# A change to a kernel

A Trainium2 kernel in Tile. Each change is traced through the code before it is run; then its result is given, and at the end why.

## The inputs

From the reference program:

~~~python
D_MODEL = 1024
BATCH = 1
SEQ = 256
DEPTH = 1
GRID_W = 64
CTX_LEN = 256
N_HEADS = 8
HEAD_DIM = 64
ATT_W = N_HEADS * HEAD_DIM
WIN_H = 8
WIN_W = 16
POOL_WINDOWS = (2, 4, 8, 16)
POOL_GROUPS = 4
POOL_DIM = 128
POOL_W = POOL_GROUPS * POOL_DIM
PROJ_W = 3 * ATT_W + POOL_W + 2 * D_MODEL
SPLIT_POINTS = (ATT_W, 2 * ATT_W, 3 * ATT_W, 3 * ATT_W + POOL_W, 3 * ATT_W + POOL_W + D_MODEL)
N_GROUPS = 4
EXPERTS_PER_GROUP = 8
N_EXPERTS = N_GROUPS * EXPERTS_PER_GROUP
TOP_K_EXPERT = 2
D_EXPERT = 512
N_MOD = 6
DEEPNORM_ALPHA = (2.0 * DEPTH) ** 0.25
DEEPNORM_BETA = (8.0 * DEPTH) ** -0.25
LN_EPS = 1e-5
NEG_INF = -1e30
kernel_name = "hybrid_natten_pool_hmoe_dit"
~~~

The reference program's inputs, by name, type and shape:

~~~text
x: float32 [1, 256, 1024]
c: float32 [1, 1024]
ctx: float32 [1, 256, 1024]
c_ctx: float32 [1024]
ln_in_g: float32 [1024]
ln_in_b: float32 [1024]
w_mod: float32 [1, 1024, 6144]
b_mod: float32 [1, 6144]
w_in: float32 [1, 1024, 4096]
rpb: float32 [1, 8, 15, 31]
w_pool_grp: float32 [1, 4, 128, 128]
pool_scale: float32 [1, 512]
w_attn_proj: float32 [1, 512, 1024]
w_pool_proj: float32 [1, 512, 1024]
w_out: float32 [1, 1024, 1024]
ln1_g: float32 [1, 1024]
ln1_b: float32 [1, 1024]
w_router_group: float32 [1, 1024, 4]
b_router_group: float32 [1, 4]
w_router_expert: float32 [1, 1024, 32]
b_router_expert: float32 [1, 32]
w_expert_gate: float32 [1, 32, 1024, 512]
w_expert_up: float32 [1, 32, 1024, 512]
w_expert_down: float32 [1, 32, 512, 1024]
ln2_g: float32 [1, 1024]
ln2_b: float32 [1, 1024]
~~~

## The kernel

This version passes the check below.

~~~python
from contextlib import ExitStack
import concourse.bass as bass
import concourse.tile as tile
from concourse import mybir
from concourse.bass import ds
from concourse._compat import with_exitstack
F32 = mybir.dt.float32
F32R = mybir.dt.float32r
BF = mybir.dt.bfloat16
I32 = mybir.dt.int32
AF = mybir.ActivationFunctionType
OP = mybir.AluOpType
AX = mybir.AxisListType
PSUM = bass.MemoryType.PSUM
D = 1024
KD = 8
T = 256
H = 8
NE = 32
FE = 512
CAP = 64
OV = 25
EG = 2
ALPHA = 2.0 ** 0.25
EPS = 1e-5
NEG = -1e30
WINS = (2, 4, 8, 16)
PIECES = (slice(0, 512), slice(512, 768), slice(768, 1024))
@with_exitstack
def block_kernel(ctx, tc, x, cx, cols, rows, gate_bias, bands, w_mod, w_in, bias, w_grp, w_attn, w_pool, w_out,
                 w_rg, w_re, b_r, w_gate, w_up, w_down, out):
    nc = tc.nc
    P = 128
    keep = ctx.enter_context(tc.tile_pool(name="keep", bufs=1))
    longs = ExitStack()
    N = longs.enter_context(tc.tile_pool(name="N", bufs=1))
    ring = ctx.enter_context(tc.tile_pool(name="ring", bufs=8, side="right"))
    ps = ctx.enter_context(tc.tile_pool(name="ps", bufs=1, space=PSUM))
    V = nc.vector
    def acc(name):
        return ps.tile([P, 512], F32, tag="acc", bufs=4, name=name)
    def two(name):
        return ps.tile([P, 512], F32, tag="two", bufs=2, name=name)
    def tmpb(name):
        return ps.tile([P, 512], F32, tag="tmp", bufs=2, name=name)
    def big(shape, name):
        return ring.tile(shape, F32, tag="big", name=name)
    def split(hi, lo, src, low=None):
        nc.scalar.copy(hi, src)
        (low or V).tensor_sub(lo, src, hi.bitcast(F32))
    def mm3(o, ws, i0, ms, j0, start, stop):
        for n, (a, b) in enumerate(((0, 0), (0, 1), (1, 0))):
            nc.tensor.matmul(o, lhsT=ws[a][i0], rhs=ms[b][j0], start=start and n == 0, stop=stop and n == 2,
                             skip_group_check=True)
    def flat(t):
        return t.rearrange("p a b -> p (a b)")
    ALL = slice(None)
    colt = keep.tile([P, 84], F32, name="colt")
    nc.sync.dma_start(colt, cols)
    G_IN, B_IN, B_SH, B_SC, C_LAT, C_CTX, L1G, L1B, B_SH2, B_SC2, P_SC = range(0, 88, 8)
    ident = keep.tile([P, P], F32, name="ident")
    nc.gpsimd.memset(ident, 1.0)
    nc.gpsimd.affine_select(ident, ident, pattern=[[1, P]], compare_op=OP.is_equal, fill=0.0, base=0,
                            channel_multiplier=-1)
    epst = keep.tile([P, 1], F32, name="epst")
    nc.gpsimd.memset(epst, EPS)
    selc = N.tile([P, 2], F32, name="selc")
    nc.gpsimd.tensor_add(selc, ident[:, 0:2], ident[:, 32:34])
    nc.gpsimd.tensor_add(selc, selc, ident[:, 64:66])
    nc.gpsimd.tensor_add(selc, selc, ident[:, 96:98])
    ones = N.tile([P, P], F32, name="ones")
    nc.gpsimd.memset(ones, 1.0)
    onesb = N.tile([P, P], BF, name="onesb")
    nc.gpsimd.memset(onesb, 1.0)
    before = N.tile([P, P], BF, name="before")
    nc.gpsimd.affine_select(before, onesb, pattern=[[1, P]], compare_op=OP.is_gt, fill=0.0, base=0,
                            channel_multiplier=-1)
    iota = keep.tile([P, CAP], F32, name="iota")
    nc.gpsimd.iota(iota, pattern=[[1, CAP]], base=1, channel_multiplier=0, allow_small_or_imprecise_dtypes=True)
    zeros = N.tile([P, 256], F32, name="zeros")
    nc.gpsimd.memset(zeros, 0.0)
    rev = N.tile([P, NE], F32, name="rev")
    nc.gpsimd.iota(rev, pattern=[[-1, NE]], base=NE, channel_multiplier=0, allow_small_or_imprecise_dtypes=True)
    hrow = [N.tile([P, D], F32, name=f"hrow{i}") for i in range(2)]
    g2b = keep.tile([P, D], F32, name="g2b")
    sil = N.tile([P, KD, 32], F32, name="sil")
    kv = keep.tile([P, 8, 512], F32, tag="k16", name="kv")
    kT, vr = kv[:, 0:4, :], kv[:, 4:8, :]
    xbs = ExitStack()
    XB = xbs.enter_context(tc.tile_pool(name="XB", bufs=2))
    wss = ExitStack()
    W = wss.enter_context(tc.tile_pool(name="W", bufs=4))
    xas = ExitStack()
    XA = xas.enter_context(tc.tile_pool(name="XA", bufs=2))
    gts = ExitStack()
    G = gts.enter_context(tc.tile_pool(name="G", bufs=1))
    atts = ExitStack()
    Q = atts.enter_context(tc.tile_pool(name="Q", bufs=1))
    S1 = atts.enter_context(tc.tile_pool(name="S1", bufs=2))
    ctxs = ExitStack()
    C = ctxs.enter_context(tc.tile_pool(name="C", bufs=2))
    def x4(X, name, dt=F32):
        return X.tile([P, D], dt, tag="x4", bufs=2, name=name)
    def moments(src, name):
        st = keep.tile([P, 2, 6], F32, tag="st", bufs=2, name=name + "st")
        for i in range(2):
            V.bn_stats(st[:, i, :], src[i])
        mv = keep.tile([P, 4], F32, tag="mv", bufs=4, name=name + "mv")
        V.bn_aggr(mv[:, 0:2], flat(st))
        nc.scalar.activation(mv[:, 2:3], mv[:, 1:2], AF.Sqrt, bias=epst, scale=1.0)
        V.reciprocal(mv[:, 3:4], mv[:, 2:3])
        return mv
    def halves(t):
        return [t[:, 512 * j:512 * j + 512] for j in range(2)]
    V.memset(sil, 0.0)
    for j, c0 in enumerate((C_LAT, C_CTX)):
        with tc.high_priority():
            nc.scalar.activation(sil[:, :, j], colt[:, c0:c0 + 8], AF.Silu)
    mu4 = N.tile([P, 4], F32, name="mu4")
    with tc.high_priority():
        nc.scalar.activation(mu4[:, 0:1], epst, AF.Sqrt)
    w_in_k = w_in.rearrange("(k p) f -> p k f", p=P)
    w_mod_k = w_mod.rearrange("(k p) f -> p k f", p=P)
    wqs, wms = {}, {}
    def load_mod(k):
        wms[k] = big([P, KD, 2, P], f"wm{k}")
        for s in range(2):
            nc.sync.dma_start(wms[k][:, :, s, :], w_mod_k[:, :, D * s + P * k:D * s + P * k + P])
    def load_qk(k):
        if k % 2 == 0:
            wqs[k] = wqs[k + 1] = big([P, 2, D], f"wq{k}")
        nc.sync.dma_start(wqs[k][:, k % 2, :], w_in_k[:, k, 0:D])
    xn = []
    load_mod(0)
    for i in range(4):
        t = x4((XA, XB)[i // 2], f"xn{i}")
        nc.sync.dma_start(t, (x if i < 2 else cx)[P * (i % 2):P * (i % 2) + P, :])
        xn.append(t)
    load_qk(0)
    def normalise(i):
        mv = moments(halves(xn[i]), f"x{i}")
        if i % 2:
            V.tensor_scalar(xn[i], xn[i], mv[:, 0:1], mv[:, 3:4], op0=OP.subtract, op1=OP.mult)
        else:
            V.scalar_tensor_tensor(mv[:, 2:3], mv[:, 0:1], -1.0, mv[:, 3:4], op0=OP.mult, op1=OP.mult)
            nc.scalar.activation(xn[i], xn[i], AF.Identity, bias=mv[:, 2:3], scale=mv[:, 3:4])
    def wsplit(src, name, low=None):
        hi = W.tile([P, 512], F32R, tag="whi", name=name + "h")
        lo = W.tile([P, 512], F32R, tag="wlo", name=name + "l")
        split(hi, lo, src, low)
        return hi, lo
    hL = G.tile([P, 2, KD, 256], F32R, name="hL")
    hC = C.tile([P, 2, KD, 256], F32R, bufs=1, name="hC")
    hTs = [(t[:, 0], t[:, 1]) for t in (hL, hC)]
    qa = [two(f"qa{i}") for i in range(2)]
    ka = [acc(f"ka{i}") for i in range(4)]
    bst = Q.tile([P, H, 6, 64], F32, name="bst")
    qT = Q.tile([P, 4, 256], F32, name="qT")
    def modulation(k):
        if k:
            load_mod(k)
            load_qk(k)
        wm = wms[k]
        pm = tmpb(f"pm{k}")
        for j in range(KD):
            g = j % 4
            nc.tensor.matmul(pm[32 * g:32 * g + 32, 0:256], lhsT=sil[:, j, :], rhs=wm[:, j], start=j < 4,
                             stop=j >= 4)
        pms = C.tile([P, 2, P], F32, tag="pms", name=f"pms{k}")
        V.tensor_copy(flat(pms), pm[:, 0:256])
        for s in range(2):
            nc.tensor.matmul(pm[:, 256 + 2 * s:258 + 2 * s], lhsT=pms[:, s, :], rhs=selc, start=True, stop=True)
        mc = C.tile([P, 2, 2], F32, tag="mc", name=f"mc{k}")
        V.tensor_scalar(mc[:, 0], pm[:, 256:258], colt[:, B_SH + k:B_SH + k + 1], None, op0=OP.add)
        V.tensor_scalar(mc[:, 1], pm[:, 258:260], colt[:, B_SC + k:B_SC + k + 1], 1.0, op0=OP.add, op1=OP.add)
        sc = C.tile([P, 2, 2], F32, tag="sc", name=f"sc{k}")
        V.scalar_tensor_tensor(sc[:, 0], mc[:, 1], colt[:, B_IN + k:B_IN + k + 1], mc[:, 0], op0=OP.mult,
                               op1=OP.add)
        V.tensor_scalar(sc[:, 1], mc[:, 1], colt[:, G_IN + k:G_IN + k + 1], None, op0=OP.mult)
        return sc
    def modulate(k, sc, js):
        pt = tmpb(f"pt{k}{js[0]}")
        hm = C.tile([P, 512], F32, tag="hm", name=f"hm{k}{js[0]}")
        for i in range(2 * js[0], 2 * js[-1] + 2):
            nc.tensor.transpose(pt[:, P * i:P * i + P], xn[i][:, P * k:P * k + P], ident)
        for j in js:
            hs = slice(256 * j, 256 * j + 256)
            V.tensor_scalar(hm[:, hs], pt[:, hs], sc[:, 1, j:j + 1], sc[:, 0, j:j + 1], op0=OP.mult, op1=OP.add)
            split(hTs[j][0][:, k, :], hTs[j][1][:, k, :], hm[:, hs])
    def queries_keys(k):
        ws = wsplit(wqs[k][:, k % 2, 0:512], f"wqs{k}")
        for m in range(4):
            mm3(qa[m // 2][:, 256 * (m % 2):256 * (m % 2) + 256], ws, (ALL, slice(P * m, P * m + P)),
                hTs[0], (ALL, k), k == 0 and m % 2 == 0, k == 7)
        ws = wsplit(wqs[k][:, k % 2, 512:1024], f"wks{k}")
        for m in range(4):
            for j in range(2):
                mm3(ka[m][:, 256 * j:256 * j + 256], ws, (ALL, slice(P * m, P * m + P)), hTs[j], (ALL, k),
                    k == 0 and j == 0, k == 7)
    sc0 = modulation(0)
    for i in range(2):
        normalise(i)
    modulate(0, sc0, (0,))
    for i in range(2, 4):
        normalise(i)
    modulate(0, sc0, (1,))
    for k in range(KD):
        if k + 1 < KD:
            modulate(k + 1, modulation(k + 1), (0, 1))
        queries_keys(k)
    for i in range(2):
        nc.scalar.activation(flat(qT[:, 2 * i:2 * i + 2, :]), qa[i], AF.Copy, scale=0.125)
    for m in range(4):
        V.tensor_copy(kT[:, m, :], ka[m])
    nc.sync.dma_start(bst, bias)
    for r in range(2):
        b = bst[64 * r:64 * r + 64]
        v = b[:, :, :, 0:48].rearrange("p h j c -> p (h j) c")
        nc.gpsimd.affine_select(v, v, pattern=[[0, 48], [1, 48]], compare_op=OP.is_ge, fill=NEG, base=8,
                                channel_multiplier=-1)
        v = b[:, :, :, 16:64].rearrange("p h j c -> p (h j) c")
        nc.gpsimd.affine_select(v, v, pattern=[[0, 48], [-1, 48]], compare_op=OP.is_ge, fill=NEG, base=7 - 16,
                                channel_multiplier=1)
    gin, bin_ = (N.tile([P, D], F32, tag=f"bc{i}", name=f"gb{i}") for i in range(2))
    for i, t in enumerate((gin, bin_)):
        nc.sync.dma_start(t, rows[:, D * i:D * i + D].to_broadcast([P, D]))
    for i in range(2):
        nc.gpsimd.tensor_mul(hrow[i], xn[i], gin)
        nc.gpsimd.tensor_add(hrow[i], hrow[i], bin_)
    G2c = keep.tile([P, KD], F32, name="G2c")
    B2c = keep.tile([P, KD], F32, name="B2c")
    shc = N.tile([P, KD], F32, name="shc")
    scc = N.tile([P, KD], F32, name="scc")
    gbias = N.tile([P, 2, 256], F32, name="gbias")
    for j in range(4):
        nc.sync.dma_start(gbias[32 * j:32 * j + 1], gate_bias[j:j + 1])
    sums = []
    def mod_sum(n, E=V):
        wm = big([P, KD, 256], f"wr{n}")
        nc.sync.dma_start(wm, w_mod_k[:, :, 2048 + 256 * n:2304 + 256 * n])
        ms = N.tile([P, 256], F32, tag="ms", bufs=2, name=f"ms{n}")
        if E is V:
            V.tensor_scalar(ms, wm[:, 0, :], sil[:, 0, 0:1], None, op0=OP.mult)
            for k in range(1, KD):
                V.scalar_tensor_tensor(ms, wm[:, k, :], sil[:, k, 0:1], ms, op0=OP.mult, op1=OP.add)
        else:
            E.tensor_mul(wm, wm, sil[:, :, 0:1].to_broadcast([P, KD, 256]))
            for h in (4, 2):
                E.tensor_add(wm[:, 0:h], wm[:, 0:h], wm[:, h:2 * h])
            E.tensor_add(ms, wm[:, 0], wm[:, 1])
        if n // 4 in (0, 3):
            p = 32 * (n % 4)
            E.tensor_add(ms[p:p + 1], ms[p:p + 1], gbias[p:p + 1, n // 12])
        sums.append((n, ms))
    def mod_use():
        if not sums:
            return
        n, ms = sums.pop(0)
        if n // 4 in (0, 3):
            pb = tmpb(f"pb{n}")[:, 0:256]
            nc.tensor.matmul(pb, lhsT=ones, rhs=ms, start=True, stop=True)
            nc.scalar.copy((g2b if n // 4 else g1b)[:, 256 * (n % 4):256 * (n % 4) + 256], pb)
            return
        pb = tmpb(f"pb{n}")[:, 0:2]
        for kk in range(2):
            nc.tensor.matmul(pb[:, kk:kk + 1], lhsT=ms.rearrange("q (p kk) -> q kk p", kk=2)[:, kk, :],
                             rhs=ones[:, 0:1], start=True, stop=True)
        c = slice(2 * (n % 4), 2 * (n % 4) + 2)
        def cc(base):
            return colt[:, base + 2 * (n % 4):base + 2 * (n % 4) + 2]
        if n // 4 == 1:
            V.tensor_add(shc[:, c], pb, cc(B_SH2))
        else:
            V.tensor_add(scc[:, c], pb, cc(B_SC2))
            V.scalar_tensor_tensor(G2c[:, c], scc[:, c], 1.0, cc(L1G), op0=OP.add, op1=OP.mult)
            V.scalar_tensor_tensor(B2c[:, c], scc[:, c], 1.0, cc(L1B), op0=OP.add, op1=OP.mult)
            V.tensor_add(B2c[:, c], B2c[:, c], shc[:, c])
    def scores(n):
        tt, h = n // 8, n % 8
        hr = slice(64 * (h % 2), 64 * (h % 2) + 64)
        s = two(f"s{n}")
        nc.tensor.matmul(s, lhsT=qT[hr, h // 2, P * tt:P * tt + P], rhs=kT[hr, h // 2, :], start=True, stop=True)
        sb = S1.tile([P, 512], F32, tag="sb", bufs=4, name=f"sb{n}")
        mx = S1.tile([P, 8], F32, tag="mx", bufs=6, name=f"mx{n}")
        V.tensor_tensor_reduce(sb[:, 0:256], s[:, 0:256], flat(bst[:, h, 2 - 2 * tt:6 - 2 * tt, :]), 1.0,
                               -3.0e38, OP.add, OP.max, mx[:, 0:1])
        V.tensor_tensor_reduce(sb[:, 256:512], s[:, 256:512], zeros, 1.0, mx[:, 0:1], OP.add, OP.max, mx[:, 1:2])
        V.tensor_scalar(mx[:, 2:3], mx[:, 1:2], -1.0, None, op0=OP.mult)
        nc.scalar.activation(sb, sb, AF.Exp, bias=mx[:, 2:3], scale=1.0, accum_out=mx[:, 3:4])
        V.reciprocal(mx[:, 4:5], mx[:, 3:4])
        V.tensor_scalar(sb, sb, mx[:, 4:5], None, op0=OP.mult)
        sbs[n] = sb
    def turn_p(n):
        sb = sbs.pop(n)
        pt = tmpb(f"ptt{n}")
        for j in range(4):
            nc.tensor.transpose(pt[:, P * j:P * j + P], sb[:, P * j:P * j + P], ident)
        t = S.tile([P, 4, P], F32, tag="pT", bufs=4, name=f"pT{n}")
        nc.scalar.copy(flat(t), pt)
        pTs[n] = t
    sbs, done = {}, [3]
    for n in range(done[0]):
        scores(n)
    g1b = N.tile([P, D], F32, tag="bc0", name="g1b")
    va = [acc(f"va{i}") for i in range(4)]
    for k in range(KD):
        if k % 4 == 0:
            wv = big([P, 4, 512], f"wv{k}")
            nc.sync.dma_start(wv, w_in_k[:, k:k + 4, 1024:1536])
        mod_use()
        if k % 2 == 1:
            mod_sum(k // 2)
        ws = wsplit(wv[:, k % 4, :], f"wvs{k}")
        for i in range(4):
            mm3(va[i], hTs[i // 2], (ALL, k, slice(P * (i % 2), P * (i % 2) + P)), ws, (ALL, ALL), k == 0, k == 7)
    mod_use()
    for i in range(4):
        nc.scalar.copy(vr[:, i, :], va[i])
    ctxs.close()
    scrs = ExitStack()
    S = scrs.enter_context(tc.tile_pool(name="S", bufs=2))
    yaT = [x4(XA, f"yaT{i}", F32R).rearrange("p (k t) -> p k t", k=4) for i in range(2)]
    pTs = {}
    for i in range(16):
        for n in range(done[0], min(i + 3, 16)):
            scores(n)
        done[0] = max(done[0], min(i + 3, 16))
        turn_p(i)
        if i % 2 == 0:
            continue
        tt, m = i // 8, i % 8 // 2
        ts = slice(P * tt, P * tt + P)
        if m == 0:
            mod_use()
        if m == 1:
            mod_sum(4 + tt, nc.gpsimd)
        po = tmpb(f"po{tt}{m}")
        for j in range(4):
            for r in range(2):
                nc.tensor.matmul(po[64 * r:64 * r + 64, 0:P],
                                 lhsT=vr[:, j, 128 * m + 64 * r:128 * m + 64 * r + 64], rhs=pTs[i - 1 + r][:, j, :],
                                 start=j == 0, stop=j == 3)
        split(yaT[0][:, m, ts], yaT[1][:, m, ts], po[:, 0:P])
    scrs.close()
    atts.close()
    B = gts.enter_context(tc.tile_pool(name="B", bufs=1))
    ring2 = ctx.enter_context(tc.tile_pool(name="ring2", bufs=4, side="right"))
    wpa = keep.tile([P, 4, D], F32, tag="k16", name="wpa")
    band = big([P, 4, 2, 256], "band")
    nc.sync.dma_start(band, bands)
    ur = B.tile([P, 2, 512], F32, name="ur")
    ua = [two(f"ua{i}") for i in range(2)]
    for k in range(KD):
        if k % 4 == 0:
            wu = big([P, 4, 512], f"wu{k}")
            nc.sync.dma_start(wu, w_in_k[:, k:k + 4, 1536:2048])
        mod_use()
        if k in (1, 4):
            mod_sum(6 + k // 4)
        ws = wsplit(wu[:, k % 4, :], f"wus{k}")
        for i in range(2):
            mm3(ua[i], hTs[0], (ALL, k, slice(P * i, P * i + P)), ws, (ALL, ALL), k == 0, k == 7)
    for i in range(2):
        nc.scalar.copy(ur[:, i, :], ua[i])
    wgt = B.tile([P, 4, P], F32, name="wgt")
    nc.sync.dma_start(wgt, w_grp.rearrange("g i o -> i g o"))
    ypT = [x4(XB, f"ypT{i}", F32R).rearrange("p (k t) -> p k t", k=4) for i in range(2)]
    for g in range(4):
        pp = tmpb(f"pp{g}")
        for i, t0, t1 in ((0, 0, 136), (1, 136, 256), (1, 120, 136)):
            nc.tensor.matmul(pp[:, t0:t1], lhsT=ur[:, i, P * g:P * g + P], rhs=band[:, g, i, t0:t1],
                             start=i == 0, stop=i == 1, skip_group_check=True)
        pd = B.tile([P, 256], F32, tag="pd", bufs=2, name=f"pd{g}")
        nc.scalar.copy(pd, pp[:, 0:256])
        pq = tmpb(f"pq{g}")
        nc.tensor.matmul(pq[:, 0:256], lhsT=wgt[:, g, :], rhs=pd, start=True, stop=True)
        py = B.tile([P, 256], F32, tag="pd", bufs=2, name=f"py{g}")
        nc.scalar.activation(py, pq[:, 0:256], AF.Copy, scale=colt[:, P_SC + g:P_SC + g + 1])
        split(ypT[0][:, g, :], ypT[1][:, g, :], py)
    sg = [ring2.tile([P, KD, 256], F32, tag="big2", name=f"sg{b}") for b in range(2)]
    for b in range(2):
        ga = [acc(f"ga{b}{i}") for i in range(4)]
        for k in range(KD):
            if k % 2 == 0:
                wg = big([P, 2, D], f"wg{b}{k}")
                nc.sync.dma_start(wg, w_in_k[:, k:k + 2, 2048 + D * b:2048 + D * b + D])
            for j in range(2):
                ws = wsplit(wg[:, k % 2, 512 * j:512 * j + 512], f"wgs{b}{k}{j}", nc.gpsimd if j > b else V)
                for m in range(4):
                    mm3(ga[2 * j + m // 2][:, 256 * (m % 2):256 * (m % 2) + 256], ws,
                        (ALL, slice(P * m, P * m + P)), hTs[0], (ALL, k), k == 0 and m % 2 == 0, k == 7)
            mod_use()
            if k in ((0, 2, 4, 6), (2, 5))[b]:
                mod_sum(8 + k // 2 if b == 0 else 12 + k // 4)
        for i in range(4):
            nc.scalar.activation(flat(sg[b][:, 2 * i:2 * i + 2, :]), ga[i], AF.Sigmoid)
    gts.close()
    ring3 = ctx.enter_context(tc.tile_pool(name="ring3", bufs=3, side="right"))
    for b, w in enumerate((w_attn, w_pool)):
        wk = w.rearrange("(k p) f -> p k f", p=P)
        pj = [acc(f"pj{b}{i}") for i in range(4)]
        for k in range(4):
            if k % 2 == 0:
                wp = big([P, 2, D], f"wp{b}{k}") if b else wpa[:, k:k + 2, :]
                nc.sync.dma_start(wp, wk[:, k:k + 2, :])
            for j in range(2):
                ws = wsplit(wp[:, k % 2, 512 * j:512 * j + 512], f"wps{b}{k}{j}")
                for m in range(4):
                    mm3(pj[2 * j + m // 2][:, 256 * (m % 2):256 * (m % 2) + 256], ws,
                        (ALL, slice(P * m, P * m + P)), (yaT, ypT)[b], (ALL, k),
                        k == 0 and m % 2 == 0, k == 3)
            mod_use()
            if k == 1:
                mod_sum(14 + b)
        if b == 0:
            xas.close()
            ring5 = ctx.enter_context(tc.tile_pool(name="ring5", bufs=1, side="right"))
        if b == 1:
            mT = keep.tile([P, 2, KD, 256], F32R, tag="k16", name="mT")
        for i in range(4):
            s = flat(sg[b][:, 2 * i:2 * i + 2, :])
            V.tensor_mul(s, pj[i], s)
            if b == 1:
                o = flat(sg[0][:, 2 * i:2 * i + 2, :])
                nc.gpsimd.tensor_add(o, o, s)
                split(flat(mT[:, 0, 2 * i:2 * i + 2, :]), flat(mT[:, 1, 2 * i:2 * i + 2, :]), o)
    rw = N.tile([P, D], F32, tag="bc1", name="rw")
    wr, GW, BW = (rw[:, 288 * i:288 * i + 288].rearrange("p (k e) -> p k e", k=KD) for i in range(3))
    wr4 = wr.rearrange("p (a b) e -> p a b e", a=4)
    for w, e in ((w_rg, slice(0, 4)), (w_re, slice(4, 36))):
        for a in range(4):
            nc.sync.dma_start(wr4[:, a, :, e], w.rearrange("(a p b) e -> a p b e", a=4, b=2)[a])
    V.tensor_mul(GW, wr, G2c.unsqueeze(2).to_broadcast([P, KD, 36]))
    V.tensor_mul(BW, wr, B2c.unsqueeze(2).to_broadcast([P, KD, 36]))
    gb = N.tile([P, 72], F32, name="gb")
    for i, t in enumerate((GW, BW)):
        V.tensor_reduce(gb[:, 36 * i:36 * i + 36], t.rearrange("p k e -> p e k"), axis=AX.X, op=OP.add)
    brow = N.tile([1, 36], F32, name="brow")
    nc.sync.dma_start(brow, b_r)
    V.tensor_add(gb[0:1, 36:72], gb[0:1, 36:72], brow)
    pgb = tmpb("pgb")[:, 0:72]
    nc.tensor.matmul(pgb, lhsT=ones, rhs=gb, start=True, stop=True)
    gbs = N.tile([P, 72], F32, name="gbs")
    V.tensor_copy(gbs, pgb)
    w_out_k = w_out.rearrange("(k p) f -> p k f", p=P)
    pls = [two(f"pl{i}") for i in range(2)]
    rT = [x4(XB, f"rT{j}").rearrange("p (k t) -> p k t", k=4) for j in range(2)]
    mT2 = (mT[:, 0], mT[:, 1])
    rst = [N.tile([P, 2, 6], F32, name=f"rst{i}") for i in range(2)]
    def logits(j, i):
        for k in range(4):
            nc.tensor.matmul(pls[i][:, 0:36], lhsT=rT[j][:, k, P * i:P * i + P], rhs=GW[:, 4 * j + k, :],
                             start=j == 0 and k == 0, stop=j == 1 and k == 3)
    for j in range(2):
        cs = slice(512 * j, 512 * j + 512)
        oa = [acc(f"oa{i}{j}") for i in range(2)]
        todo = []
        for k in range(KD):
            if k % 4 == 0:
                wo = big([P, 4, 512], f"wo{j}{k}")
                nc.sync.dma_start(wo, w_out_k[:, k:k + 4, cs])
            nc.gpsimd.tensor_mul(wo[:, k % 4, :], wo[:, k % 4, :], g1b[:, cs])
            ws = wsplit(wo[:, k % 4, :], f"wos{j}{k}")
            if k < 4:
                for i in range(2):
                    mm3(oa[i], mT2, (ALL, k, slice(P * i, P * i + P)), ws, (ALL, ALL), k == 0, False)
            else:
                todo.append((k, ws))
        for i in range(2):
            ts = slice(P * i, P * i + P)
            for k, ws in todo:
                mm3(oa[i], mT2, (ALL, k, ts), ws, (ALL, ALL), False, k == 7)
            h = hrow[i][:, cs]
            V.scalar_tensor_tensor(h, h, ALPHA, oa[i], op0=OP.mult, op1=OP.add)
            V.bn_stats(rst[i][:, j, :], h)
            pt = tmpb(f"pth{i}{j}")
            hv = h.rearrange("p (a q b) -> p a b q", a=2, b=2)
            for k in range(4):
                nc.tensor.transpose(pt[:, P * k:P * k + P], hv[:, k // 2, k % 2, :], ident)
            nc.scalar.copy(rT[j][:, :, ts], pt.rearrange("p (a b) -> p a b", a=4))
        if j == 0:
            for i in range(2):
                logits(0, i)
    wss.close()
    ring4 = ctx.enter_context(tc.tile_pool(name="ring4", bufs=2, side="right"))
    mvs = []
    for i in range(2):
        logits(1, i)
    xbs.close()
    ring6 = ctx.enter_context(tc.tile_pool(name="ring6", bufs=1, side="right"))
    lg = N.tile([P, 2, 36], F32, name="lg")
    hx = keep.tile([P, 2, 2, KD, P], F32R, tag="k16", name="hx")
    for i in range(2):
        mv = N.tile([P, 5], F32, name=f"rmv{i}")
        V.bn_aggr(mv[:, 0:2], flat(rst[i]))
        nc.scalar.activation(mv[:, 2:3], mv[:, 1:2], AF.Sqrt, bias=epst, scale=1.0)
        V.reciprocal(mv[:, 3:4], mv[:, 2:3])
        V.tensor_scalar(mv[:, 4:5], mv[:, 3:4], -1.0, None, op0=OP.mult)
        mvs.append(mv)
    for i in range(2):
        V.scalar_tensor_tensor(lg[:, i, :], gbs[:, 0:36], mvs[i][:, 0:1], pls[i][:, 0:36], op0=OP.mult, op1=OP.subtract)
        V.scalar_tensor_tensor(lg[:, i, :], lg[:, i, :], mvs[i][:, 4:5], gbs[:, 36:72], op0=OP.mult, op1=OP.add)
    for i in range(2):
        hv = [hx[:, a, i].rearrange("p (a b) q -> p a b q", a=4) for a in range(2)]
        z = N.tile([P, D], F32, tag=f"bc{i}", name=f"z{i}")
        V.tensor_tensor(mvs[i][:, 2:3], mvs[i][:, 0:1], mvs[i][:, 4:5], op=OP.mult)
        for o, v in ((hv[0], hrow[i].rearrange("p (a q b) -> p a b q", a=4, b=2)), (z, hrow[i])):
            nc.scalar.activation(o, v, AF.Identity, bias=mvs[i][:, 2:3], scale=mvs[i][:, 3:4])
        nc.gpsimd.tensor_sub(hv[1], z.rearrange("p (a q b) -> p a b q", a=4, b=2), hv[0].bitcast(F32))
    def rt(shape, name):
        return N.tile(shape, F32, name=name)
    def kt(shape, name):
        return keep.tile(shape, F32, name=name)
    def bc(a, n):
        return a.unsqueeze(2).to_broadcast([P, 2, n])
    def ttr(o, a, b, op, m):
        V.tensor_tensor_reduce(o, a, b, 1.0, -3.0e38, op, OP.max, m)
    warm = two("warm")
    for _ in range(3):
        nc.tensor.matmul(warm[0:36], lhsT=lg[:, 1, :], rhs=hrow[1][:, 0:512], start=True, stop=True)
    gm = rt([P, 2], "gm")
    V.tensor_reduce(gm, lg[:, :, 0:4], axis=AX.X, op=OP.max)
    g4 = rt([P, 2, 4], "g4")
    gx = rt([P, 2], "gx")
    V.tensor_tensor(g4, lg[:, :, 0:4], bc(gm, 4), op=OP.is_equal)
    for i in range(2):
        ttr(g4[:, i], g4[:, i], rev[:, NE - 4:NE], OP.mult, gx[:, i:i + 1])
    for i in range(2):
        V.tensor_scalar(g4[:, i], g4[:, i], gx[:, i:i + 1], -3.0e38, op0=OP.not_equal, op1=OP.mult)
    se = [rt([P, 2, NE], f"se{j}") for j in range(2)]
    mm = rt([P, 2, 2], "mm")
    for i in range(2):
        ttr(se[0][:, i].rearrange("p (g e) -> p g e", g=4), lg[:, i, 4:36].rearrange("p (g e) -> p g e", g=4),
            g4[:, i, :].unsqueeze(2).to_broadcast([P, 4, 8]), OP.add, mm[:, i, 0:1])
    eq = [rt([P, 2, NE], f"eq{j}") for j in range(2)]
    oh = [kt([P, 2, NE], f"oh{j}") for j in range(2)]
    ox = rt([P, 2, 2], "ox")
    asg = N.tile([P, 2, NE], BF, name="asg")
    for j in range(2):
        V.tensor_tensor(eq[j], se[j], bc(mm[:, :, j], NE), op=OP.is_equal)
        for i in range(2):
            ttr(eq[j][:, i], eq[j][:, i], rev, OP.mult, ox[:, i, j:j + 1])
        for i in range(2):
            if j == 0:
                V.tensor_scalar(oh[0][:, i], eq[0][:, i], ox[:, i, 0:1], -3.0e38, op0=OP.is_equal, op1=OP.mult)
            else:
                V.scalar_tensor_tensor(asg[:, i], eq[1][:, i], ox[:, i, 1:2], oh[0][:, i], op0=OP.is_equal,
                                       op1=OP.add)
        if j == 0:
            for i in range(2):
                ttr(se[1][:, i], se[0][:, i], oh[0][:, i], OP.add, mm[:, i, 1:2])
            for i in range(2):
                V.tensor_scalar(oh[0][:, i], eq[0][:, i], ox[:, i, 0:1], None, op0=OP.is_equal)
    for i in range(2):
        V.tensor_scalar(oh[1][:, i], eq[1][:, i], ox[:, i, 1:2], None, op0=OP.is_equal)
    E = nc.gpsimd
    ge = kt([P, 2, 4], "ge")
    E.tensor_sub(ge, lg[:, :, 0:4], bc(gm, 4))
    nc.scalar.activation(ge, ge, AF.Exp)
    gs = kt([P, 2, 2], "gs")
    E.tensor_add(gs, ge[:, :, 0:2], ge[:, :, 2:4])
    E.tensor_add(gs[:, :, 0], gs[:, :, 0], gs[:, :, 1])
    ee = kt([P, 2], "ee")
    E.tensor_sub(ee, mm[:, :, 1], mm[:, :, 0])
    nc.scalar.activation(ee, ee, AF.Exp)
    dn = kt([P, 2], "dn")
    E.tensor_mul(dn, ee, gs[:, :, 0])
    E.tensor_add(dn, dn, gs[:, :, 0])
    pw = kt([P, 2, 2], "pw")
    V.reciprocal(pw[:, :, 0], dn)
    E.tensor_mul(pw[:, :, 1], pw[:, :, 0], ee)
    comb = keep.tile([P, 2, NE], F32, name="comb")
    E.tensor_mul(comb, oh[0], bc(pw[:, :, 0], NE))
    E.tensor_mul(oh[1], oh[1], bc(pw[:, :, 1], NE))
    E.tensor_add(comb, comb, oh[1])
    pos = keep.tile([P, 2, NE], F32, name="pos")
    for i in range(2):
        pl = tmpb(f"pc_{i}")
        if i == 1:
            nc.tensor.matmul(pl[:, 0:NE], lhsT=onesb, rhs=asg[:, 0, :], start=True, stop=False)
        nc.tensor.matmul(pl[:, 0:NE], lhsT=before, rhs=asg[:, i, :], start=i == 0, stop=True)
        V.scalar_tensor_tensor(pos[:, i, :], pl[:, 0:NE], 1.0, asg[:, i, :], op0=OP.add, op1=OP.mult)
    pl = tmpb("pcnt")
    for i in range(2):
        nc.tensor.matmul(pl[:, 0:NE], lhsT=onesb, rhs=asg[:, i, :], start=i == 0, stop=i == 1)
    cnt = keep.tile([P, 1], I32, name="cnt")
    V.tensor_reduce(cnt, pl[:, 0:NE], axis=AX.X, op=OP.max)
    longs.close()
    M = ctx.enter_context(tc.tile_pool(name="M", bufs=2))
    ring7 = ctx.enter_context(tc.tile_pool(name="ring7", bufs=1, side="right"))
    pinned = [True]
    def pin(ins):
        return tc.keep_in_program_order(ins) if pinned[0] else ins
    def mm(*a, **k):
        return pin(nc.tensor.matmul(*a, **k))
    def tr(*a):
        return pin(nc.tensor.transpose(*a))
    def dispatch(n, posv, combv, io, tag):
        w = n * CAP
        OH = keep.tile([P, 2, EG * CAP], F32R, tag="OH", name="OH" + tag)[:, :, 0:w]
        OG = M.tile([P, 2, w], F32, tag="OG", name="OG" + tag)
        for i in range(2):
            o = OH[:, i, :].rearrange("p (e s) -> p e s", e=n)
            V.tensor_tensor(o, io.unsqueeze(1).to_broadcast([P, n, CAP]),
                            posv[:, i, :].unsqueeze(2).to_broadcast([P, n, CAP]), op=OP.is_equal)
        for i in range(2):
            o = OH[:, i, :].rearrange("p (e s) -> p e s", e=n)
            V.tensor_tensor(OG[:, i, :].rearrange("p (e s) -> p e s", e=n), o.bitcast(F32),
                            combv[:, i, :].unsqueeze(2).to_broadcast([P, n, CAP]), op=OP.mult)
        xg = M.tile([P, KD, w], F32, tag="xg", name="xg" + tag)
        def step(k2):
            pd = tmpb("pd" + tag + str(k2))
            for kk in range(2):
                k = 2 * k2 + kk
                for a in range(4):
                    mm(pd[:, w * kk:w * kk + w], lhsT=hx[:, a % 2, a // 2, k, :],
                                     rhs=OH[:, a // 2, :], start=a == 0, stop=a == 3)
                src = pd[:, w * kk:w * kk + w]
                if kk:
                    nc.scalar.activation(xg[:, k, :], src, AF.Identity, bias=B2c[:, k:k + 1], scale=G2c[:, k:k + 1])
                else:
                    V.tensor_scalar(xg[:, k, :], src, G2c[:, k:k + 1], B2c[:, k:k + 1], op0=OP.mult, op1=OP.add)
        return xg, OG, step
    def gate_up(xg, c0, wgu, tag, mid=None):
        gu = two("gu" + tag).rearrange("p (a b) -> p a b", a=2)
        for k in range(KD):
            if mid:
                mid(k)
            w = wgu(k)
            for f in range(2):
                mm(gu[64 * f:64 * f + 64], lhsT=xg[:, k, c0:c0 + CAP],
                                 rhs=w[:, :, 256 * f:256 * f + 256], start=k == 0, stop=k == 7)
        si = M.tile([P, 256], F32, tag="si", bufs=1, name="si" + tag)
        nc.scalar.activation(si, gu[:, 0, :], AF.Silu)
        V.tensor_mul(si, gu[:, 1, :], si)
        return si
    def turn(si, tag):
        pt = tmpb("pat" + tag)
        for m in range(2):
            tr(pt[:, P * m:P * m + P], si[:, P * m:P * m + P], ident)
        aT = M.tile([P, 2, 2, CAP], F32, tag="aT", bufs=2, name="aT" + tag)
        nc.scalar.copy(aT.rearrange("p a b c -> p (a b c)"), pt[:, 0:256])
        return aT
    def down(aT, wd, ypt, par, tag, part=None):
        y = tmpb("y" + tag) if part is None else part[0]
        for f in range(4) if part is None else part[1]:
            w = wd(f)
            for d in range(2):
                mm(y[64 * d:64 * d + 64], lhsT=aT[:, f % 2, f // 2, :],
                                 rhs=w[:, 512 * d:512 * d + 512], start=f == 0, stop=f == 3)
        if f != 3:
            return
        yp = ypt()
        for d in range(2):
            V.tensor_mul(yp[64 * par:64 * par + 64, 512 * d:512 * d + 512], y[64 * d:64 * d + 64],
                         g2b[64 * d:64 * d + 64, 512 * d:512 * d + 512])
        return yp
    def spread_back(OG, c0, n, tag):
        po = tmpb("pot" + tag)
        for i in range(2):
            tr(po[0:n, P * i:P * i + P], OG[:, i, c0:c0 + n], ident)
        OT = M.tile([P, 256], F32, tag="OT", bufs=1, name="OT" + tag)
        V.tensor_copy(OT[0:n], po[0:n, 0:256])
        return OT
    r1, r2, r3, r4 = (ring, "big"), (ring2, "big2"), (ring3, "big3"), (ring4, "big4")
    order = [r2] * 2 + [r3] * 3 + [r1] * 4 + [r2] * 2 + [r1] * 4 + [r4] * 2 + [(ring6, "big6"), (ring7, "big7")]
    order.insert(5, (ring5, "big5"))
    slot = [0]
    def wtile(shape, name):
        r, t = order[slot[0] % 20]
        slot[0] += 1
        return r.tile(shape, F32, tag=t, name=name)
    def load_gate_up(e, between=None):
        ts = []
        for q in range(4):
            if between and q == 3:
                between()
            t = wtile([P, 2, 2, 512], f"wgu{e}_{q}")
            for s, w in enumerate((w_gate, w_up)):
                nc.sync.dma_start(t[:, s], w[e].rearrange("(a p b) f -> a p b f", a=4, b=2)[q])
            ts.append(t)
        return lambda k: ts[k // 2][:, :, k % 2, :]
    def load_down(e):
        ts = []
        for q in range(2):
            t = wtile([P, 2, D], f"wd{e}_{q}")
            wk = w_down[e].rearrange("(k p) f -> p k f", p=P)
            for c in PIECES if e == NE - 1 and q == 1 else (ALL,):
                nc.sync.dma_start(t[:, :, c], wk[:, 2 * q:2 * q + 2, c])
            ts.append(t)
        return lambda f: ts[f // 2][:, f % 2, :]
    ya = [[acc(f"ya{i}{d}") for d in range(2)] for i in range(2)]
    def group(e0, n):
        es = slice(e0, e0 + n)
        return dispatch(n, pos[:, :, es], comb[:, :, es], iota, f"d{e0}")
    def overflow():
        with tc.For_i(0, NE, 1) as ev:
            pe = M.tile([P, 2, 2], F32, tag="pe", bufs=1, name="pe")
            V.tensor_copy(pe[:, 0, :].unsqueeze(2), pos[:, :, ds(ev, 1)])
            V.tensor_copy(pe[:, 1, :].unsqueeze(2), comb[:, :, ds(ev, 1)])
            def wgu(k):
                t = M.tile([P, 2, 512], F32, tag="yp", bufs=1, name=f"owg{k}")
                for s, w in enumerate((w_gate, w_up)):
                    nc.gpsimd.dma_start(t[:, s:s + 1, :],
                                      w[ds(ev, 1)].rearrange("o (a p b) f -> p (o a) b f", a=4, b=2)[:, k // 2, k % 2:k % 2 + 1, :])
                return t
            def wd(f):
                t = M.tile([P, 1, D], F32, tag="yp", bufs=1, name=f"owd{f}")
                nc.gpsimd.dma_start(t, w_down[ds(ev, 1)].rearrange("o (k p) f -> p (o k) f", p=P)[:, f:f + 1, :])
                return t[:, 0, :]
            for b in range(1, T // CAP):
                io = M.tile([P, CAP], F32, tag="io", bufs=1, name=f"io{b}")
                V.tensor_scalar(io, iota, float(CAP * b), None, op0=OP.add)
                xg, OG, step = dispatch(1, pe[:, 0, :].unsqueeze(2), pe[:, 1, :].unsqueeze(2), io, f"o{b}")
                si = gate_up(xg, 0, wgu, f"o{b}", lambda k: k % 2 or step(k // 2))
                yp = down(turn(si, f"o{b}"), wd, lambda: M.tile([P, D], F32, tag="yp", bufs=1, name=f"ypo{b}"), 0, f"o{b}")
                OT = spread_back(OG, 0, CAP, f"o{b}")
                for i in range(2):
                    for d in range(2):
                        cs = slice(512 * d, 512 * d + 512)
                        po = tmpb(f"po{b}{i}{d}")
                        mm(po, lhsT=OT[0:CAP, P * i:P * i + P], rhs=yp[0:CAP, cs], start=True,
                                         stop=True)
                        V.tensor_add(res[:, i, cs], res[:, i, cs], po)
    def two_rows(i, name):
        r, t = wtile([P, 2, D], name + "r"), wtile([P, 2, D], name)
        nc.sync.dma_start(r[0:1], rows[:, D * i:D * i + 2 * D])
        for j in range(2):
            for d in range(2):
                c = slice(512 * d, 512 * d + 512)
                nc.gpsimd.partition_broadcast(t[:, j, c], r[0:1, j, c])
        return t
    def first_residual():
        r = wtile([P, 2, D], "res")
        l1 = two_rows(2, "l1")
        for i in range(2):
            o = r[:, i]
            a, b = (hx[:, j, i].rearrange("p (a b) q -> p a b q", a=4).bitcast(F32) for j in range(2))
            V.tensor_add(o.rearrange("p (a q b) -> p a b q", a=4, b=2), a, b)
            V.scalar_tensor_tensor(o, o, ALPHA, l1[:, 0], op0=OP.mult, op1=OP.mult)
            V.scalar_tensor_tensor(o, l1[:, 1], ALPHA, o, op0=OP.mult, op1=OP.add)
        return r
    loaded, groups, acts, outs = {}, {}, {}, {}
    def last_two(e):
        wds = [[], []]
        def ld(i, q):
            t = wtile([P, 2, D], f"wd{e + i}_{q}")
            wk = w_down[e + i].rearrange("(k p) f -> p k f", p=P)
            for c in PIECES if i and q else (ALL,):
                nc.sync.dma_start(t[:, :, c], wk[:, 2 * q:2 * q + 2, c])
            wds[i].append(t)
        gus = [load_gate_up(e), load_gate_up(e + 1, lambda: ld(0, 0))]
        for i, q in ((0, 1), (1, 0), (1, 1)):
            ld(i, q)
        loaded[e], loaded[e + 1] = ((gus[i], lambda f, ts=wds[i]: ts[f // 2][:, f % 2, :]) for i in range(2))
    def load_ahead(e):
        if e < NE - 2:
            loaded[e] = (load_gate_up(e), load_down(e))
        elif e == NE - 2:
            last_two(e)
    def finish(e, part=None):
        if e % 2 == 0 and e // 2 not in outs:
            OG = groups[e // 2][1]
            outs[e // 2] = (spread_back(OG, 0, 2 * CAP, f"e{e}"), M.tile([P, D], F32, tag="yp", bufs=1, name=f"yp{e}"))
        yp = outs[e // 2][1]
        down(acts[e], loaded[e][1], lambda: yp, e % 2, f"e{e}", part)
    def gather_pair(g):
        OT, yp = outs[g]
        for i in range(2):
            for d in range(2):
                mm(ya[i][d], lhsT=OT[:, P * i:P * i + P], rhs=yp[:, 512 * d:512 * d + 512],
                                 start=g == 0, stop=False)
    load_ahead(0)
    load_ahead(1)
    groups[0] = group(0, EG)
    acts_in = {}
    def ahead(g):
        if g not in groups:
            groups[g] = group(EG * g, EG)
            for k2 in range(4):
                groups[g][2](k2)
    for e in range(NE):
        if e == OV - 1:
            res = first_residual()
        load_ahead(e + 2)
        if e == NE - 4:
            l2 = two_rows(4, "l2")
        ahead(e // 2)
        def mid(k):
            if e == 0 and k % 2 == 0:
                groups[0][2](k // 2)
            if e == NE - 1 and k == 1:
                acts[e - 1] = turn(acts_in.pop(e - 1), f"e{e - 1}")
            if e == NE - 1 and k == 6:
                finish(e - 1, (y30, (0, 1)))
        if e == NE - 1:
            y30 = tmpb(f"ye{e - 1}")
        si = gate_up(groups[e // 2][0], CAP * (e % 2), loaded[e][0], f"e{e}", mid)
        if e == NE - 2:
            gather_pair(e // 2 - 1)
            acts_in[e] = si
        elif e == NE - 1:
            finish(e - 1, (y30, (2, 3)))
            acts[e] = turn(si, f"e{e}")
        else:
            if e % 2 == 0 and e and e != OV + 1:
                gather_pair(e // 2 - 1)
            if e % 2 == 1 and e != OV:
                ahead(e // 2 + 1)
            acts[e] = turn(si, f"e{e}")
            finish(e)
            if e == OV:
                gather_pair(e // 2)
        if e == OV:
            most = nc.values_load(cnt[0:1, 0:1], min_val=0, max_val=T)
            with tc.If(most > CAP):
                pinned[0] = False
                overflow()
                pinned[0] = True
        if e == OV + 1:
            for i in range(2):
                for d in range(2):
                    mm(ya[i][d], lhsT=ident, rhs=res[:, i, 512 * d:512 * d + 512], start=False,
                                     stop=False)
    aT = acts[NE - 1]
    wd = loaded[NE - 1][1]
    OT, yp = outs[NE // 2 - 1]
    ys = [t(f"yl{n}") for n, t in enumerate((two, two, tmpb))]
    def piece(n, fs):
        c, y = PIECES[n], ys[n]
        w = (c.stop - c.start) // 2
        for f in fs:
            for d in range(2):
                mm(y[64 * d:64 * d + 64, 0:w], lhsT=aT[:, f % 2, f // 2, :],
                                 rhs=wd(f)[:, c.start + w * d:c.start + w * d + w], start=f == 0, stop=f == 3)
        if fs[-1] == 3:
            for d in range(2):
                o = slice(c.start + w * d, c.start + w * d + w)
                V.tensor_mul(yp[64:128, o], y[64 * d:64 * d + 64, 0:w], g2b[64 * d:64 * d + 64, o])
    def gather(n):
        c = PIECES[n]
        for i in range(2):
            mm(ya[i][c.start // 512][:, c.start % 512:c.start % 512 + c.stop - c.start],
                             lhsT=OT[:, P * i:P * i + P], rhs=yp[:, c], start=False, stop=n != 1)
    for n in range(3):
        piece(n, (0, 1))
    for n in range(3):
        piece(n, (2, 3))
        if n:
            gather(n - 1)
    gather(2)
    l2g, l2b = l2[:, 0], l2[:, 1]
    fx = tc.keep_in_program_order
    fin = keep.tile([P, 2, D], F32, tag="k16", name="fin")
    mvs = []
    for i in range(2):
        st = M.tile([P, 4, 6], F32, name=f"fst{i}", bufs=1)
        for j in range(4):
            V.bn_stats(st[:, j, :], ya[i][j // 2][:, 256 * (j % 2):256 * (j % 2) + 256])
        mv = M.tile([P, 5], F32, name=f"fmv{i}", bufs=1)
        V.bn_aggr(mv[:, 0:2], flat(st))
        nc.scalar.activation(mv[:, 2:3], mv[:, 1:2], AF.Sqrt, bias=epst, scale=1.0)
        V.reciprocal(mv[:, 3:4], mv[:, 2:3])
        mvs.append(mv)
    for i in range(2):
        for d in range(2):
            cs = slice(512 * d, 512 * d + 512)
            f = fin[:, i, cs]
            fx(V.scalar_tensor_tensor(f, ya[i][d], mvs[i][:, 0:1], l2g[:, cs], op0=OP.subtract, op1=OP.mult))
            if i == 0:
                nc.scalar.activation(f, f, AF.Copy, scale=mvs[i][:, 3:4])
                fx(nc.gpsimd.tensor_add(f, f, l2b[:, cs]))
            else:
                fx(V.scalar_tensor_tensor(f, f, mvs[i][:, 3:4], l2b[:, cs], op0=OP.mult, op1=OP.add))
            fx(nc.sync.dma_start(out[P * i:P * i + P, cs], f))
def kernel(**inputs):
    import numpy as np
    import concourse.bacc as bacc
    from concourse.bass_utils import run_bass_kernel_spmd as run
    a = {k: np.asarray(v) for k, v in inputs.items()}
    def col(v):
        return np.asarray(v).reshape(-1, 128).T
    def pair(v):
        return np.asarray(v).reshape(4, 128, 2).transpose(1, 0, 2).reshape(128, 8)
    b_mod = a["b_mod"][0]
    arrays = {}
    arrays["x"] = a["x"][0]
    arrays["ctx"] = a["ctx"][0]
    arrays["cols"] = np.concatenate(
        [col(a["ln_in_g"]), col(a["ln_in_b"]), col(b_mod[0:1024]), col(b_mod[1024:2048]), col(a["c"][0]),
         col(a["c_ctx"]), pair(a["ln1_g"][0]), pair(a["ln1_b"][0]), pair(b_mod[3072:4096]), pair(b_mod[4096:5120]),
         col(a["pool_scale"][0])], axis=1)
    arrays["rows"] = np.concatenate(
        [a["ln_in_g"], a["ln_in_b"], a["ln1_g"][0], a["ln1_b"][0], a["ln2_g"][0], a["ln2_b"][0]])[None]
    arrays["gate_bias"] = np.stack([b_mod[2048:3072].reshape(4, 256), b_mod[5120:6144].reshape(4, 256)], axis=1)
    s, t = np.arange(256)[:, None], np.arange(256)[None, :]
    bands = []
    for w in WINS:
        lo, hi = np.maximum(t - w // 2, 0), np.minimum(t + w // 2, 256)
        bands.append(((s >= lo) & (s < hi)) / np.float32(hi - lo) - (s == t))
    arrays["bands"] = np.stack(bands).astype(np.float32).reshape(4, 2, 128, 256).transpose(2, 0, 1, 3)
    arrays["w_mod"] = a["w_mod"][0]
    arrays["w_in"] = a["w_in"][0]
    qc = np.arange(64)
    col_off = np.clip(qc[None, :] - qc[:, None], -15, 15) + 15
    row_off = np.arange(6)[None, :] + 5 - np.arange(2)[:, None]
    rpb = a["rpb"][0]
    bias = rpb[:, row_off[:, :, None, None], col_off[None, None]]
    arrays["bias"] = bias.transpose(1, 3, 0, 2, 4).reshape(128, 8, 6, 64)
    for n in ("w_pool_grp", "w_attn_proj", "w_pool_proj", "w_out", "w_router_group", "w_router_expert"):
        arrays[n] = a[n][0]
    arrays["b_r"] = np.concatenate([a["b_router_group"][0], a["b_router_expert"][0]])[None]
    for n in ("w_expert_gate", "w_expert_up", "w_expert_down"):
        arrays[n] = a[n][0]
    nc = bacc.Bacc("TRN2", target_bir_lowering=False, num_devices=1)
    feed, args = {}, []
    for n, v in arrays.items():
        v = np.ascontiguousarray(v)
        feed[f"in_{n}_dram"] = v
        args.append(nc.dram_tensor(f"in_{n}_dram", v.shape, mybir.dt.from_np(v.dtype), kind="ExternalInput").ap())
    args.append(nc.dram_tensor("out_0_dram", (T, D), F32, kind="ExternalOutput").ap())
    with tile.TileContext(nc) as tc:
        block_kernel(tc, *args)
    r = run(nc, [feed], core_ids=[0])
    return r.results[0]["out_0_dram"].reshape(1, T, D)
~~~

## The check

Each version is built for the chip and then run in the instruction-level simulator with its race detector on. The run must end, and the outputs must be finite and agree with the reference within bounds. A version can fail by a data race, a semaphore race, a deadlock, NaN or inf, wrong values, a read of memory that it has not written, or a refusal by the build. The simulator fills memory that was never written with NaN and refuses most reads of bytes that still belong to an earlier tile. Tile gives a tile its slot at its first write; tiles of one tag take their slots in the order in which the code first writes them, while other ready work may be reordered; a deadlock over slots is found when the kernel is built.

## Change 1, to the kernel above

~~~diff
--- before.py
+++ after.py
@@ -588,7 +588,7 @@
     longs.close()
     M = ctx.enter_context(tc.tile_pool(name="M", bufs=2))
     ring7 = ctx.enter_context(tc.tile_pool(name="ring7", bufs=1, side="right"))
-    pinned = [True]
+    pinned = [False]
     def pin(ins):
         return tc.keep_in_program_order(ins) if pinned[0] else ins
     def mm(*a, **k):
@@ -642,8 +642,8 @@
         nc.scalar.copy(aT.rearrange("p a b c -> p (a b c)"), pt[:, 0:256])
         return aT
     def down(aT, wd, ypt, par, tag, part=None):
-        y = tmpb("y" + tag) if part is None else part[0]
-        for f in range(4) if part is None else part[1]:
+        y, fs = part or (tmpb("y" + tag), range(4))
+        for f in fs:
             w = wd(f)
             for d in range(2):
                 mm(y[64 * d:64 * d + 64], lhsT=aT[:, f % 2, f // 2, :],
@@ -762,14 +762,13 @@
         if e % 2 == 0 and e // 2 not in outs:
             OG = groups[e // 2][1]
             outs[e // 2] = (spread_back(OG, 0, 2 * CAP, f"e{e}"), M.tile([P, D], F32, tag="yp", bufs=1, name=f"yp{e}"))
-        yp = outs[e // 2][1]
+        OT, yp = outs[e // 2]
         down(acts[e], loaded[e][1], lambda: yp, e % 2, f"e{e}", part)
-    def gather_pair(g):
-        OT, yp = outs[g]
-        for i in range(2):
-            for d in range(2):
-                mm(ya[i][d], lhsT=OT[:, P * i:P * i + P], rhs=yp[:, 512 * d:512 * d + 512],
-                                 start=g == 0, stop=False)
+        if e % 2 == 1:
+            for i in range(2):
+                for d in range(2):
+                    mm(ya[i][d], lhsT=OT[:, P * i:P * i + P], rhs=yp[:, 512 * d:512 * d + 512],
+                                     start=e == 1, stop=e == NE - 1)
     load_ahead(0)
     load_ahead(1)
     groups[0] = group(0, EG)
@@ -785,44 +784,39 @@
         load_ahead(e + 2)
         if e == NE - 4:
             l2 = two_rows(4, "l2")
-        ahead(e // 2)
         def mid(k):
             if e == 0 and k % 2 == 0:
                 groups[0][2](k // 2)
-            if e == NE - 1 and k == 1:
+            if e - 1 in acts_in and k == 1:
                 acts[e - 1] = turn(acts_in.pop(e - 1), f"e{e - 1}")
+            if e - 1 in acts and k == 4:
+                if e != NE - 1:
+                    finish(e - 1)
             if e == NE - 1 and k == 6:
                 finish(e - 1, (y30, (0, 1)))
+        if e == 30:
+            pinned[0] = True
         if e == NE - 1:
             y30 = tmpb(f"ye{e - 1}")
-        si = gate_up(groups[e // 2][0], CAP * (e % 2), loaded[e][0], f"e{e}", mid)
-        if e == NE - 2:
-            gather_pair(e // 2 - 1)
-            acts_in[e] = si
-        elif e == NE - 1:
-            finish(e - 1, (y30, (2, 3)))
-            acts[e] = turn(si, f"e{e}")
-        else:
-            if e % 2 == 0 and e and e != OV + 1:
-                gather_pair(e // 2 - 1)
-            if e % 2 == 1 and e != OV:
-                ahead(e // 2 + 1)
-            acts[e] = turn(si, f"e{e}")
+        if e % 2 == 0 and e:
+            ahead(e // 2)
+        acts_in[e] = gate_up(groups[e // 2][0], CAP * (e % 2), loaded[e][0], f"e{e}", mid)
+        if e in (0, OV):
+            acts[e] = turn(acts_in.pop(e), f"e{e}")
             finish(e)
-            if e == OV:
-                gather_pair(e // 2)
+        if e % 2 == 1 and e != OV and e + 1 < NE:
+            ahead(e // 2 + 1)
         if e == OV:
             most = nc.values_load(cnt[0:1, 0:1], min_val=0, max_val=T)
             with tc.If(most > CAP):
-                pinned[0] = False
                 overflow()
-                pinned[0] = True
         if e == OV + 1:
             for i in range(2):
                 for d in range(2):
                     mm(ya[i][d], lhsT=ident, rhs=res[:, i, 512 * d:512 * d + 512], start=False,
                                      stop=False)
-    aT = acts[NE - 1]
+    finish(NE - 2, (y30, (2, 3)))
+    aT = turn(acts_in.pop(NE - 1), f"e{NE - 1}")
     wd = loaded[NE - 1][1]
     OT, yp = outs[NE // 2 - 1]
     ys = [t(f"yl{n}") for n, t in enumerate((two, two, tmpb))]
~~~

### Trace

**Step 1. The diff, hunk by hunk.**
- `pinned = [False]`: PE instructions issued through `mm` and `tr` are no longer kept in program order until `e == 30`.
- `down`: `y, fs = part or (tmpb("y" + tag), range(4))`. This touches PSUM tag `tmp` (2 slots).
- `finish`: unpacks `OT, yp` and, for odd `e`, issues the four gather matmuls into `ya` (tag `acc`, 4 banks). `gather_pair` is gone.
- `mid`: a turn of `e - 1` at k = 1, a `finish(e - 1)` at k = 4. Tags `tmp`, `aT` (2), `OT` (1), `yp` (1).
- Loop tail: every `si` goes into `acts_in`. Turn and finish are immediate only for `e in (0, OV)`. `ahead` calls are moved. The pin toggles around `overflow()` are gone.
- After the loop: the second half of `finish(30)`, then the turn of expert 31.

**Step 2. `down` with `part`.** For `part=None` the tuple gives a fresh `tmp` tile and f = 0..3. With `(y30, (0, 1))` the loop ends at f = 1 and `if f != 3: return` leaves. With `(y30, (2, 3))` it reaches the multiply. Expert 30 is even, so neither call gathers. This matches the earlier arithmetic.

**Step 3. Start and stop of `ya`.** `start=e == 1` falls on the first gather, pair 0. It is issued once, from `mid` of trip 2. Each `ya[i][d]` is a full 512-column bank, so `first_mm` clears only its own bank. `stop=e == NE - 1` is never true, because `finish(31)` is never called; the final `gather(n)` closes the sums with `stop=n != 1`. The Trainium skill (PSUM page) states that `last_mm` has no observable effect on hardware. `res` is added by the identity matmuls at e = 26, after the start.

**Step 4. First trips of the loop.** At e = 0, `acts_in[0]` is set, then `e in (0, OV)` holds: it is popped, `acts[0] = turn(...)`, and `finish(0)` runs. At e = 1, k = 1, `0 in acts_in` is false. At k = 4 the test is `if e - 1 in acts`. Does anything remove key 0 from `acts`? `finish` only reads `acts[e]`, and the only pops are on `acts_in`. So `finish(0)` runs a second time.

What does that repeat do? `outs[0]` exists, so `OT` and `yp` are reused. `down` recomputes the same rows 0:64 of `yp` from the same `aT` and `wd0`. Ring indices: `wd0` holds 4 and 5; load 3 at e = 1 takes 18..23, that is slots 18, 19, 0..3, so `wd0` is still held. Expert 0 is even, so no gather. The repeat costs time and changes no value.

**Step 5. A middle trip, e = 10.** k = 1 turns 9, k = 4 finishes 9 and gathers pair 4 from `outs[4]`. At e = 11, k = 4, `finish(10)` first writes a new `OT` and `yp` (one slot each), whose previous tiles had their last read in that gather. `aT` needs two slots at most. `si` of 10 is read by the turn at e = 11, k = 1, before `si` of 11 is written. These close.

**Step 6. Weights held one trip longer.** At trip e the load of e + 2 starts at index 6e+12, plus 3 after e = 24, replacing 6e−8.. or 6e−5... The latter includes `wd{e-1}`, now read at k = 4 of trip e. The new DMA waits for that read, and the read does not need that DMA, so there is no cycle. At e = 25, load 27 takes 165..170, replacing 145..150: experts 24 and 25, all read before the `If`. This explains why `finish(25)` is forced there.

**Step 7. The trip e = OV = 25.** `mid` at k = 4 runs `finish(24)`, creating `outs[12]`. After `gate_up`, `acts[25]` is set and `finish(25)` runs with its gather of pair 12. Then comes `tc.If(most > CAP)` with `overflow()`.

At e = 26, k = 4, `25 in acts` is true for the same reason as in step 4, and `finish(25)` runs again. Expert 25 is odd, so two things repeat: the write of `yp[64:128]`, and the gather reading `OT` and `yp` of pair 12 with `start=False`. If it could run, experts 24 and 25 would count twice in `ya`.

**Step 8. Can the repeat run at all?** `overflow()` stands between the two calls. It takes from the same pool `tag="yp", bufs=1` (`owg0` first), `tag="OT", bufs=1`, and three `aT` tiles on 2 slots. The slot of `yp24` can pass to `owg0` only after every accessor of `yp24`, which now includes the multiply and gather at e = 26. `OT` has the same form, and `aT25`, which the repeated `down` also reads, holds one of the two `aT` slots.

Could the repeated work be scheduled ahead of the `If`? The contents of an `If` are a unit, not interleaved with outside work. Also, the repeat writes a new `tmp` tile, the second `ye25`. Tiles of one tag are first written in code order, so overflow's own `tmp` tiles (`pd`, `pat`, `y`, `pot`, `po`) come before it. Those of expert iteration b = 1 after `gate_up` need `owg0`, which needs the slot. The circle is: `owg0` waits for `yp24`, `yp24` waits for the second `ye25`, and the second `ye25` waits for overflow's `tmp` tiles, which wait for `owg0`. It exists whatever the value of `cnt`, since the block is scheduled in any case.

**Step 9. Remaining places.** Unpinned PE work still carries its data dependencies. At e = 31, `finish(30)` is skipped at k = 4 and done in halves, with `pot` first written before `y30`. `ahead(e // 2)` at even e is a no-op where the odd trip did it; at e = 26 it makes group 13, as intended after the `If`.

**Step 10. Weighing.** The repeated `finish(25)` is certain. Its doubled sum would give wrong values, but the circle of slots through the `If` is met earlier, while the kernel is being built. The forecast is a deadlock, with wrong values as the alternative if the slots were somehow granted.

Verdict before the run: it deadlocks (chance of passing: 3 in 100).

### Result

The version deadlocked.

~~~text
DeadlockException: Deadlock detected!
Tile owg0_5230 (needed by I-5193, BassTileConditionalBlock from kernel.py::811) is waiting for a slot of tag 'yp' of pool 'M' (bufs=1); all of that tag's slots are held by yp24_5136.
Tile wgu28_3_5635 (needed by I-5636, InstDMACopy from kernel.py::680) is waiting for a slot of tag 'big' of pool 'ring' (bufs=8); all of that tag's slots are held by wd25_0_4934, wd25_1_4936, wd27_0_5113, wgu27_1_5104, wgu27_2_5107, wgu27_3_5110, wgu28_1_5629, wgu28_2_5632.
Tile wgu29_0_5732 (needed by I-5733, InstDMACopy from kernel.py::680) is waiting for a slot of tag 'big4' of pool 'ring4' (bufs=2); all of that tag's slots are held by res_5031, wd28_1_5640.
Tile wgu29_2_5738 (needed by I-5739, InstDMACopy from kernel.py::680) is waiting for a slot of tag 'big7' of pool 'ring7' (bufs=1); all of that tag's slots are held by wgu26_0_5045.
Tile wgu29_3_5741 (needed by I-5742, InstDMACopy from kernel.py::680) is waiting for a slot of tag 'big2' of pool 'ring2' (bufs=4); all of that tag's slots are held by wd27_1_5115, wgu26_1_5048, wgu26_2_5051, wgu28_0_5626.
Tile wd29_1_5746 (needed by I-5747, InstDMACopy from kernel.py::689) is waiting for a slot of tag 'big3' of pool 'ring3' (bufs=3); all of that tag's slots are held by wd26_0_5057, wd26_1_5059, wgu26_3_5054.
Tile wgu30_2_5847 (needed by I-5848, InstDMACopy from kernel.py::680) is waiting for a slot of tag 'big5' of pool 'ring5' (bufs=1); all of that tag's slots are held by wgu27_0_5101.
If the tiles on a line above must be live at the same time, raise bufs= for their tag or give some of them another tag.
  line 916, in kernel: with tile.TileContext(nc) as tc:
~~~

## Trying a fix

Steps 7 and 8 found this. `owg0_5230`, needed by the conditional block I-5193, waits for the one `yp` slot, which `yp24_5136` holds for the repeated `finish(25)` behind the `If`. The guard `if e - 1 in acts and k == 4:` must skip experts 0 and `OV`.

~~~diff
--- before.py
+++ after.py
@@ -790,5 +790,5 @@
             if e - 1 in acts_in and k == 1:
                 acts[e - 1] = turn(acts_in.pop(e - 1), f"e{e - 1}")
-            if e - 1 in acts and k == 4:
+            if e - 1 in acts and e - 1 not in (0, OV) and k == 4:
                 if e != NE - 1:
                     finish(e - 1)
~~~

With the guard, trips 1 and 26 finish nothing again, so every accessor of `yp24`, its `OT` and the `aT` of expert 25 precedes the `If`, and pair 12 is gathered once. The ring lines of the message should clear with it, since load 28 and later wait only for reads that can then run. What remains is the unpinned PE order before trip 30, where a slot or accumulation hazard could still be hidden; the counts recounted here show none. Chance of passing: 84 in 100.

The patched version passed the check.

The run confirms that the repeats set off the deadlock: guarding them clears the ring lines too, though it was not run on a chip. The patch cures the fault, keeps the delayed finishes and gives up nothing but the repeats. "must skip experts 0 and `OV`" is too strong: step 4 shows that expert 0's repeat changes no value, and skipping it was not tested alone. `(0, OV)` now stands in two places that have to agree.

## Why change 1 failed

A tile is released only after all its accessors, which is Tile's rule, and an `If` block is scheduled as one unit that needs its slots whatever the count is. Where the block takes a tile of a single-slot tag, the tile that holds the slot before it must therefore have no accessor that has to stay behind the block. The first kernel also ran `finish(e)` ahead of `overflow()`, but its `mid` called `finish` only at `e == NE - 1`, so no second call followed.

On a chip. The build stops while the instructions are being ordered, so no program exists and nothing reaches a chip.

The trace in hindsight. The forecast was right. Step 8 decided it, resting on the repeat found in steps 4 and 7; the message prints its pair, the overflow tile against the pair's `yp`.

Step 6 is false in "plus 3 after e = 24": `res` and the two `l1` tiles are taken before `load_ahead(e + 2)` in trip 24 itself, so that load starts at 6·24 + 12 + 3 = 159. Its 165..170 for load 27 recounts correctly. Its `wd{e-1}` is not general either: at e = 27 load 29 takes 177..182 and replaces 157..162, the two `l1` tiles and `wgu26`. Nor do these indices explain why `finish(25)` is forced in trip 25: `wd25` sits at 154 and 155, outside 145..150. What calls for it is the single slot of `yp` and of `OT`, which `overflow()` must take.

Slots come from a free pool (`wd28_1` holds a `big4` slot while the older `res` keeps the other).

The first result settles whether the repeat could slip ahead of the `If`: it did not. The leg through the second `ye25` is not printed and stays likely. The doubled sum of step 7 was never run; the patched version lacks it, since its guard emits `finish(25)` once.

To carry over. When a delayed step is triggered by membership in a dict and one trip also does the step early, check that the early path removes the key or that the trigger skips it; a repeat traced after a conditional block that cannot be scheduled ahead of it keeps its tiles alive, and the build deadlocks if the block must take a slot that they hold.
